# A change to a kernel

A Trainium2 kernel in Tile. Each change is traced through the code before it is run; then its result is given, and at the end why.

## The inputs

From the reference program:

~~~python
D_MODEL = 2048
BATCH = 1
SEQ = 256
DEPTH = 1
CHUNK = 64
Q_BLOCK = 128
EPS = 1e-6
ROPE_THETA = 10000.0
RET_HEADS = 8
RET_QK_DIM = 128
RET_V_DIM = 256
RET_QK_W = RET_HEADS * RET_QK_DIM
RET_V_W = RET_HEADS * RET_V_DIM
MLA_HEADS = 16
Q_LORA = 512
KV_LORA = 512
QK_NOPE = 128
QK_ROPE = 64
V_HEAD = 128
MLA_QK_DIM = QK_NOPE + QK_ROPE
MLA_V_W = MLA_HEADS * V_HEAD
D_FF = 4 * D_MODEL
IN_SPLITS = (RET_QK_W, RET_QK_W, RET_V_W, RET_V_W, Q_LORA, KV_LORA, QK_ROPE, D_MODEL, D_MODEL)
N_IN = sum(IN_SPLITS)
kernel_name = "hybrid_retention_mla_gated_encoder"
_drawn_inputs = setup_inputs
def setup_inputs(seed: int = 0) -> dict:
    key = jax.random.key(seed)
    ks = jax.random.split(key, 20)
    f32 = jnp.float32
    def nrm(k, shape, fan_in):
        return jax.random.normal(k, shape, f32) * (fan_in ** -0.5)
    def gain(k, shape):
        return 1.0 + 0.02 * jax.random.normal(k, shape, f32)
    x = jax.random.normal(ks[0], (BATCH, SEQ, D_MODEL), f32)
    start = jax.random.randint(ks[1], (BATCH, 1), 0, 4096, dtype=jnp.int32)
    positions = (start + jnp.arange(SEQ, dtype=jnp.int32)[None, :]).astype(jnp.int32)
    return {
        "x": x,
        "positions": positions,
        "norm_mix_g": gain(ks[2], (DEPTH, D_MODEL)),
        "w_in": nrm(ks[3], (DEPTH, D_MODEL, N_IN), D_MODEL),
        "ret_norm_g": gain(ks[4], (DEPTH, RET_V_W)),
        "w_ret_o": nrm(ks[5], (DEPTH, RET_V_W, D_MODEL), RET_V_W),
        "q_a_norm_g": gain(ks[6], (DEPTH, Q_LORA)),
        "w_q_b": nrm(ks[7], (DEPTH, Q_LORA, MLA_HEADS * MLA_QK_DIM), Q_LORA),
        "kv_a_norm_g": gain(ks[8], (DEPTH, KV_LORA)),
        "w_kv_b": nrm(ks[9], (DEPTH, KV_LORA, MLA_HEADS * (QK_NOPE + V_HEAD)), KV_LORA),
        "w_mla_o": nrm(ks[10], (DEPTH, MLA_V_W, D_MODEL), MLA_V_W),
        "w_out": nrm(ks[11], (DEPTH, D_MODEL, D_MODEL), D_MODEL),
        "norm_mlp_g": gain(ks[12], (DEPTH, D_MODEL)),
        "w_up": nrm(ks[13], (DEPTH, D_MODEL, D_FF), D_MODEL),
        "w_down": nrm(ks[14], (DEPTH, D_FF, D_MODEL), D_FF),
        "norm_f_g": gain(ks[15], (D_MODEL,)),
    }
def setup_inputs(seed=0):
    import zlib
    import numpy as np
    out = dict(_drawn_inputs(seed))
    spreads = {}
    factors = {'norm_mix_g': 3.887,
     'ret_norm_g': 22.912,
     'q_a_norm_g': 24.533,
     'kv_a_norm_g': 26.908,
     'norm_mlp_g': 12.366,
     'norm_f_g': 20.905}
    for name, (base, spread) in spreads.items():
        noise = np.random.default_rng([zlib.crc32(name.encode()), seed]).standard_normal(out[name].shape)
        drawn = base * np.exp(spread * noise) if base else spread * noise
        out[name] = __import__('jax').numpy.asarray(drawn.astype(out[name].dtype))
    for name, factor in factors.items():
        out[name] = (out[name] * factor).astype(out[name].dtype)
    return out
~~~

## The kernel

This version passes the check below. Parts that the changes do not touch are left out, as marked.

~~~python
import itertools
import math
from contextlib import ExitStack
import numpy as np
import concourse.bass as bass
import concourse.bacc as bacc
import concourse.tile as tile
from concourse import mybir
from concourse._compat import with_exitstack
from concourse.bass_utils import run_bass_kernel_spmd
F32 = mybir.dt.float32
F32R = mybir.dt.float32r
BF16 = mybir.dt.bfloat16
I32 = mybir.dt.int32
AF = mybir.ActivationFunctionType
ALU = mybir.AluOpType
P = 128
S = 256
D = 2048
KT = D // P
LORA = 512
LT = LORA // P
RH = 8
MH = 16
CHUNK = 64
DFF = 8192
FT = DFF // P
SU = 3
SJ = KT // 2
ST = SU * 1024 // P
EARLY, LATE = 6, 2
AHEAD = 4
PAIRED = 6
MAKE = 9, 2 * EARLY + 18
SUMS = (4, 7, 10), (0, 1, 2)
MANUAL = {getattr(mybir.EngineType, n) for n in ('Activation', 'DVE', 'PE', 'SP', 'Pool')}
SSF = 68
DP = FT // 2
KP = KT // 2
XC = 2, 10
# ... lines 41 to 46 stand in the diff
FETCH = 3, 6, 10, 13, 16
KEPT = 3
MORE = 3
EPS = 1e-6
QK_SCALE = float(192.0 ** -0.5)
LOWEST = -3.4e38
WARM = 8
MASKED = -3.0e38
MAGIC = 12582912.0
INV_2PI = float(np.float32(1.0 / (2.0 * math.pi)))
C1 = 6.25
C2 = 17.0 / 512.0
C3 = float(np.float32(2.0 * math.pi - C1 - C2))
PI_F = 3.1415925
V_MIX, V_RET, V_QA, V_KV, V_MLP, V_INV = 0, 16, 32, 36, 40, 56
N_VEC = 60
FIRSTS = 6
XN = (9, 13)
ANGLES = (0,) * 6 + (2,) * 8 + (0, 0)
FILL = 1, 1, 1, 1, 1, 1, 1, 1
LEAD = S + FIRSTS * P
C_ID, C_MASK = 0, 128
N_CONST = 512
def _consts():
    c = np.zeros((P, N_CONST), np.float32)
    c[:, C_ID : C_ID + P] = np.eye(P)
    p = np.arange(P)
    own = np.where(p[None, :] // CHUNK <= p[:, None] // CHUNK, 0.0, MASKED)
    c[:, C_MASK : C_MASK + 128] = own
    c[:, C_MASK + 256 : C_MASK + 384] = own
    return c
def _rope_cols():
    c = np.zeros((P, 4), np.float32)
    p = np.arange(P)
    inv64 = (10000.0 ** (-np.arange(64, dtype=np.float64) / 64)).astype(np.float32)
    inv32 = (10000.0 ** (-np.arange(32, dtype=np.float64) / 32)).astype(np.float32)
    c[:, 0] = np.tile(inv64, 2)
    c[:, 1] = np.tile(inv32, 4)
    c[:, 2] = np.where(p < 64, 1.0, -1.0)
    c[:, 3] = np.where(p % 64 < 32, 1.0, -1.0)
    return c
def _decay():
    lg = np.log(1.0 - 2.0 ** (-5.0 - np.arange(RH)))[None, :, None, None]
    m = np.arange(P)[:, None, None, None]
    n = np.arange(P)[None, None, None, :]
    diag = np.where(
        n // CHUNK < m // CHUNK, 0.0, np.exp(lg * np.abs(n - m))
    )
    diag = np.where(n // CHUNK > m // CHUNK, np.exp(lg * (n - m)), diag)
    off = np.exp(lg * (n + P - m))
    d = np.concatenate([diag, off], axis=2) * 128.0 ** -0.5
    return np.ascontiguousarray(d.reshape(P, RH, 256).astype(np.float32))
@with_exitstack
def block_kernel(ctx: ExitStack, tc: tile.TileContext, A):
    nc = tc.nc
    V, SC, G, PE = nc.vector, nc.scalar, nc.gpsimd, nc.tensor
    act = ctx.enter_context(tc.tile_pool(name="act", bufs=6))
    wp = ctx.enter_context(tc.tile_pool(name="wp", bufs=3))
    cp = ctx.enter_context(tc.tile_pool(name="cp", bufs=1))
    pmm = ctx.enter_context(tc.tile_pool(name="pmm", bufs=4, space=bass.MemoryType.PSUM))
    pat = ctx.enter_context(tc.tile_pool(name="pat", bufs=4, space=bass.MemoryType.PSUM))
    def big(name, dt=F32, shape=(P, KT, S)):
        return act.tile(list(shape), dt, tag="act16", name=name)
    class Pair:
        def __init__(self, name):
            self.t = [big(f"{name}{i}", F32R, (P, KT // 2, 2, S)) for i in range(2)]
        def both(self, k):
            return self.t[k // 8][:, k % 8].rearrange("p j n -> p (j n)")
        def hi(self, k, sl=slice(None)):
            return self.t[k // 8][:, k % 8, 0, sl]
        def lo(self, k, sl=slice(None)):
            return self.t[k // 8][:, k % 8, 1, sl]
        def span(self, k, n):
            b = self.t[k // 8][:, k % 8 : k % 8 + n]
            return b[:, :, 0], b[:, :, 1]
    class Lora:
        def __init__(self, t):
            self.t = t
        def both(self, k):
            return self.t[:, k].rearrange("p j n -> p (j n)")
# ... lines 127 to 130 left out
    def mmps(name):
        return pmm.tile([P, 512], F32, tag="mm", name=name)
    def atps(name):
        return pat.tile([P, 512], F32, tag="at", name=name)
# ... lines 135 to 137 left out
        dt, bufs = (F32, 5) if kind == "raw" else (F32R, 4)
        return wp.tile(shape, dt, tag=kind, bufs=bufs, name=f"{kind}{uid[0]}")
    def weights(src, shape, into=None):
        raw = wtile("raw", shape)
# ... lines 142 to 159 left out
    def t_unit(out, src, x):
        ws = [weights(src[:, half * HK : (half + 1) * HK], [P, HK, P]) for half in range(2)]
        for half, w in enumerate(ws):
            t_pass1(out, w, x, half * HK, HK, half == 0)
        for half, w in enumerate(ws):
            t_pass2(out, w, x, half * HK, HK, half == 1)
    def lora_pair(src, x, spare=False):
        hi, lo = weights(src, [P, 2, LT, P])
        for i in range(2):
            ps = (atps if spare and i else mmps)(f"lt{uid[0]}{i}")
# ... lines 170 to 174 left out
    def n_unit(outs, src, x, k0, nk, start, stop):
        for kh in range(0, nk, 2):
            w = weights(src[:, kh : kh + 2], [P, 2, 512])
            first, last = start and kh == 0, stop and kh == nk - 2
            for t, out in enumerate(outs):
# ... lines 180 to 188 left out
    def combine(pair, j, o, pool=None):
        n = o.shape[1]
        if pool:
            x, q = (
                pool.tile([P, n, 2, 2, P], F32, tag=f"mix{i}", bufs=1, name=f"mix{i}{uid[0]}_{j}") for i in range(2)
            )
            q = q.rearrange("p j k t n -> p j (k t) n")
        else:
            x, q = wtile("raw", [P, n, 2, 2, P]), wtile("raw", [P, n, 4, P])
        hi, lo = pair.span(2 * j, 2 * n)
        V.tensor_tensor(
            out=x.rearrange("p j k t n -> p (j k) (t n)"), in0=hi.bitcast(F32), in1=lo.bitcast(F32), op=ALU.add
        )
        a11, a12, a21, a22 = (x[:, :, k, t] for t in range(2) for k in range(2))
        a2, a5, a6, a4 = (q[:, :, f] for f in range(4))
        yield
        V.tensor_tensor(out=a2, in0=a11, in1=a12, op=ALU.subtract)
        V.tensor_tensor(out=a5, in0=a11, in1=a21, op=ALU.subtract)
        yield
        V.tensor_tensor(out=a6, in0=a2, in1=a21, op=ALU.subtract)
        V.tensor_tensor(out=a4, in0=a6, in1=a22, op=ALU.add)
        yield
        split(o[:, :, 0], o[:, :, 1], q)
    class Combos:
# ... lines 213 to 216 left out
        def make(self, c):
            if c % 2 == 0:
                self.t.append(big(f"{self.name}{c // 2}", F32R, (P, KT // 4, 2, 4, P)))
            return combine(self.pair, 2 * c, self.t[-1][:, c % 2 * 2 : c % 2 * 2 + 2])
# ... lines 221 to 227 left out
    slot = [0]
    env = {}
    def rings(pool, more, sraw, forms, big=None):
        slot[0] = -1
        env.update(pool=pool, more=more, sraw=sraw, forms=forms, big=big)
    def pair(shape):
# ... lines 234 to 237 left out
        if env["big"]:
            t = env["big"][:, slot[0] % (4 + more) - 4]
            n = math.prod(shape[1:])
            return [t[:, i, :n].rearrange("p (a b) -> p a b", a=shape[1]) for i in range(2)]
        return [
            pool.tile(shape, F32R, tag=f"more{kind}", bufs=more, name=f"more{kind}{uid[0]}_{slot[0]}")
            for kind in ("hi", "lo")
        ]
    class Step:
# ... lines 247 to 252 left out
            self.rb = wtile("raw", [P, 2, 512])
# ... lines 254 to 256 left out
                self.ra = wtile("raw", [P, 2, 512])
# ... lines 258 to 274 left out
        def middle(self):
            pass
        def mm(self, part):
            if part == 0 and self.j == 0:
                self.qs.update({f: (mmps if f in (3, 4, 2, 5) else atps)(f"zs{uid[0]}{f}") for f in (3, 4, 2, 5, 6, 1, 7)})
# ... lines 280 to 293 left out
    class Banks:
        def __init__(self, name, half, pairs, steps):
            self.name, self.half, self.q, self.rest = name, half, {}, {}
            self.left = {f: steps for f in range(1, 8)}
            self.left[0] = 0
            for f in ROLE.values():
                self.left[f] += 2 * (pairs - steps)
        def add(self, f, a, w):
            if f not in self.q:
                self.q[f] = (mmps if (f in ROLE.values()) == (self.half == 0) else atps)(f"{self.name}{self.half}{f}")
                start = True
            else:
                start = False
            self.left[f] -= 1
            q, (ah, al), (wh, wl) = self.q[f], a, w
            PE.matmul(q, ah, wh, start=start, stop=False)
            PE.matmul(q, ah, wl, start=False, stop=False)
            PE.matmul(q, al, wh, start=False, stop=self.left[f] == 0)
    class Tokens:
# ... lines 313 to 315 left out
        def load(self):
            pass
# ... lines 318 to 326 left out
    class Eight:
# ... lines 328 to 332 left out
            self.raw[part] = wtile("raw", [P, 2, 512])
            nc.sync.dma_start(self.raw[part], self.src[:, 1:3] if part else self.src[:, 0::3])
        def prep(self, part):
            if part == 0:
                self.h.prep()
            if self.into:
                if part == 0:
                    self.over = big(f"over{uid[0]}", F32R, (P, 2, 2, 2, 512))
# ... lines 341 to 355 left out
        def after(self, part):
            pass
# ... lines 358 to 400 left out
    def stream(parts, after):
        loaded = prepped = 0
        for n, (it, h) in enumerate(parts):
# ... lines 404 to 413 left out
    def product(parts, name, src, x, sets, tmp, at, done, order):
        count = sum(isinstance(p, Seven) for p, h in parts if h == 0)
        for half in range(len(at)):
            banks = Banks(name, half, KP, len(at[half]))
            def end(banks=banks, half=half):
                sums = partial(banks, tmp)
                late = max(at[half]) > KP - 3
                later.extend([d if late else 2 * d + 1, lambda: next(sums)] for d in range(2))
            def last(part, banks=banks, half=half):
                if part:
                    for t in range(2):
                        for c in range(2):
                            later.append([2 * t + c, lambda t=t, c=c: done(banks, t, c, 2 * half + c)])
            s = list(range(len(sets)))[: len(at[half])]
            n = [j for j in order if j not in s]
            for m in range(KP):
                if m in at[half]:
                    j = s.pop(0)
                    st = Seven(banks, src[half, j], Tokens(x, j, sets), count, end if m == max(at[half]) else None)
# ... lines 433 to 500 left out
    x = Pair("x")
# ... lines 502 to 507 left out
    firsts = [(mmps if j < 4 else atps)(f"first{j}") for j in range(FIRSTS)]
# ... lines 509 to 511 left out
    def angles():
        V.tensor_copy(posf, posi)
        yield
        for j, (ang, kk) in enumerate(turned):
            V.tensor_scalar(ang, posf, vec[:, V_INV + j : V_INV + j + 1], None, op0=ALU.mult)
            yield
            for _ in range(2):
# ... lines 519 to 529 left out
    with tc.manual_schedule(engines=MANUAL):
        rows, turning = [], angles()
        def fetch(k):
            t = lead0[:, N_VEC:] if k == 0 else wtile("raw", [P, LEAD])
# ... lines 534 to 538 left out
            rows.append(t)
# ... lines 540 to 543 left out
        for _ in range(WARM):
            PE.matmul(spin, cold[:, :P], cold, start=True, stop=True)
        for k in range(KT):
# ... lines 547 to 571 left out
            for _ in range(ANGLES[k]):
                next(turning, None)
    for _ in turning:
        pass
# ... lines 576 to 592 left out
    def table(j):
# ... lines 594 to 604 left out
        tabs.append((cos, sin))
# ... lines 606 to 621 left out
    qk = big("qk", shape=(P, 2, RH, S))
    class Turned:
# ... lines 624 to 626 left out
            self.raw[part] = wtile("raw", [P, HK, P])
# ... lines 628 to 632 left out
        def mm(self, part):
# ... lines 634 to 638 left out
            if part:
# ... lines 640 to 643 left out
                if i:
                    later.append([1, lambda: rope(qk[:, :, h], vals.pop(h), *tabs[0], 64)])
    vals = {}
    rv = big("rv", shape=(P, 2, D))
    def tokens(out, act):
        def done(banks, t, c, col):
            o = out[:, t, col * 512 : (col + 1) * 512]
            V.tensor_tensor(out=o, in0=banks.q[ROLE[t, c]], in1=banks.rest[t, c], op=ALU.add)
            later.append([1, lambda: SC.activation(o, o, act, scale=rx[:, t : t + 1])])
        return done
    def run(parts, after=lambda n: None):
# ... lines 655 to 658 left out
    def room(name, more, sraw, big=None):
# ... lines 660 to 662 left out
        rings(pool, more, sraw, pool.tile([P, 2, 2, 512], F32, name=f"{name}forms"), big)
        return ctx, pool, tmp
    spare = big("sparea", F32R, (P, 2, 2, 1024))
    sums = big("sumsa", shape=(P, 8, 512))
# ... lines 667 to 670 left out
    product(parts, "rv", A["w_rv"], x, xs, tmp, SEVEN["rv"], tokens(rv, AF.Copy), range(KP))
# ... lines 672 to 674 left out
    def gates(banks, t, c, col):
# ... lines 676 to 679 left out
        later.append([1, lambda: SC.activation(o, o, AF.Silu, scale=rx[:, t : t + 1])])
    product(parts, "rg", A["w_rg_s"], x, xs, tmp, SEVEN["rg"], gates, range(KP))
    making = iter([])
    def after(n):
# ... lines 684 to 688 left out
        if n in XC:
            i = 2 * XC.index(n)
            making = combine(x, i, xc[:, i : min(i + 2, 3)], ip)
        next(making, None)
# ... lines 693 to 696 left out
    ry = Pair("ry")
    def n_cols(name, src, x, c, between=()):
        pss = [mmps(f"{name}{c}{t}") for t in range(2)]
        todo = iter(between)
        for kq in range(4):
            n_unit(pss, src[4 * c + kq], x, 4 * kq, 4, kq == 0, kq == 3)
            fn = next(todo, None)
# ... lines 704 to 707 left out
    def lora_norm(s, parts):
# ... lines 709 to 714 left out
        for i, (t, c0, ps) in enumerate(parts):
# ... lines 716 to 744 left out
    def compress():
        for t in range(2):
            pkv.append([mmps(f"kv{t}"), mmps(f"kw{t}")])
# ... lines 748 to 760 left out
    def queries():
        pcq.extend(atps(f"cq{t}") for t in range(2))
        for k in range(0, KT, 2):
# ... lines 764 to 766 left out
            if k == 2:
                for _ in key_turn():
                    pass
            else:
                next(making, None)
# ... lines 772 to 781 left out
    if True:
        preps, sds, ons = {}, {}, {}
        def ret_gates():
            for g in range(2, RH // 2):
                pss = [mmps(f"rg{g}{t}") for t in range(2)]
# ... lines 787 to 807 left out
        def ret_scores(h):
            q, k = qk[:, 0, h], qk[:, 1, h]
            qs, ks, _, dec = preps[h]
# ... lines 811 to 828 left out
            on = rp.tile([P, 2, S], F32, tag="on", bufs=3, name=f"on{h}")
# ... lines 830 to 858 left out
        gates = itertools.chain(ret_gates(), kvs)
        for h in range(RH):
            next(gates, None)
# ... lines 862 to 866 left out
            for _ in range(FILL[h]):
                next(gates, None)
            ret_values(h)
        next(kvs)
        next(kvs)
        ret_out(RH - 2)
        next(kvs)
        next(kvs)
        ret_out(RH - 1)
        spare = big("spare", F32R, (P, 2, 2, 1024))
        m1 = big("m1", shape=(P, 2, D))
    for _ in range(4):
        next(kvs)
# ... lines 880 to 883 left out
    making = itertools.chain(combine(x, 3, xd, kp), *(combine(ry, j, yc[:, j : j + 1], kp) for j in range(yc.shape[1])))
    for _ in kvs:
        pass
# ... lines 887 to 891 left out
    for _ in making:
        pass
    xs.append(xd[:, 0])
    parts = product([], "gr", A["w_gret"], x, xs, tmp, SEVEN["gr"], tokens(m1, AF.Sigmoid), range(KP))
    def after(n):
# ... lines 897 to 899 left out
        elif n == gm_at:
            cc = big("cc", F32R, shape=(P, 2 * LT, 2, S))
            gm = big("gm", shape=(P, 2, D))
            turning = itertools.chain(lora_turn(1, cns[1]), lora_turn(0, cns[0]))
        if n >= gm_at + 1:
            next(turning, None)
    product(parts, "yr", A["w_ret_o"], ry, [yc[:, i] for i in range(yc.shape[1])], tmp, SEVEN["yr"], gated, range(KP))
    gm_at = len(parts)
    gm = cc = None
    product(
        parts, "gm", A["w_gmla"], x, xs, tmp, SEVEN["gm"], lambda *a: tokens(gm, AF.Sigmoid)(*a), range(KP)
    )
    turning = iter(())
    run(parts, after)
    kctx.close()
    lp.close()
    xctx.close()
    with ExitStack() as mctx:
        mp = mctx.enter_context(tc.tile_pool(name="mp", bufs=1))
        my = Pair("my")
        heads, probs, outs = {}, {}, {}
        vkp = big("vkp", F32R, (P, 8, 512))
        kcross = vkp[:, 4].rearrange("p (j n) -> p j n", j=2)
        kround = vkp[:, 7].rearrange("p (j n) -> p j n", j=2)
        kfull = mp.tile([P, 2, P], F32, name="kfull")
        G.memset(kfull, 0.0)
        sides = [slice(64 * j, 64 * j + 64) for j in range(2)]
        for j, b in enumerate(sides):
            V.tensor_copy(kfull[b, j], kpe[b, :P])
            SC.copy(kround[b, j], kpe[b])
            SC.copy(kcross[b, 1 - j], kpe[b])
        for j, b in enumerate(sides):
            other = sides[1 - j]
            for t in range(2):
                SC.copy(kround[other, j, t * P : (t + 1) * P], kfull[other, j])
            V.tensor_tensor(out=kcross[b, j], in0=kpe[b], in1=kround[b, j].bitcast(F32), op=ALU.subtract)
        def mla_scores(h):
            q0, qs, k0, ks = heads.pop(h)
            pe0, ps = heads[h // 2, "pe"]
            j = h % 2
            pS = atps(f"ms{h}")
            PE.matmul(pS[:, :P], q0, k0, start=True, stop=False)
            PE.matmul(pS[:, :P], pe0[:, :P], kfull[:, j], start=False, stop=True)
            mm3(pS[:, P:384], (qs[:, 0], qs[:, 1]), (ks[:, 0], ks[:, 1]), stop=False)
            PE.matmul(pS[:, P:384], ps[:, j], kcross[:, j], start=False, stop=False)
            PE.matmul(pS[:, P:384], ps[:, j], kround[:, j], start=False, stop=True)
            pr = mp.tile([P, 384], F32, tag="pr", bufs=3, name=f"pr{h}")
            mx = mp.tile([P, 32], F32, tag="mx", bufs=4, name=f"mx{h}")[:, :4]
            parts = (slice(0, P), slice(P, 384))
            for j, sl in enumerate(parts):
                V.tensor_tensor_reduce(
                    pr[:, sl], pS[:, sl], mask[:, sl], QK_SCALE, LOWEST, ALU.add, ALU.max, mx[:, j : j + 1]
                )
            V.tensor_scalar(mx[:, :2], mx[:, :2], -1.0, None, op0=ALU.mult)
            for j, sl in enumerate(parts):
                SC.activation(
                    pr[:, sl], pr[:, sl], AF.Exp, bias=mx[:, j : j + 1],
                    accum_out=mx[:, 2 + j : 3 + j],
                )
            V.reciprocal(mx[:, 2:], mx[:, 2:])
            for j, sl in enumerate(parts):
                SC.activation(pr[:, sl], pr[:, sl], AF.Copy, scale=mx[:, 2 + j : 3 + j])
            probs[h] = pr
        def mla_turn(h):
            pr = probs[h]
            pT = atps(f"mt{h}")
            for b in range(3):
                PE.transpose(pT[:, b * P : (b + 1) * P], pr[:, b * P : (b + 1) * P], ident)
            pt = mp.tile([P, P], F32, tag="pt", bufs=2, name=f"pt{h}")
            SC.copy(pt, pT[:, S:384])
            pp = mp.tile([P, 2, S], F32R, tag="pp", bufs=2, name=f"pp{h}")
            split(pp[:, 0], pp[:, 1], pT[:, :S])
            probs[h] = pt, pp
        def mla_values(h):
            pt, pp = probs.pop(h)
            vs, v1 = heads[h // 4, "v"]
            if h % 2 == 0:
                outs[h // 2] = atps(f"my{h}")
            pm = outs[h // 2]
            o = (h % 2) * S
            es = slice(h % 4 * P, (h % 4 + 1) * P)
            mm3(pm[:, o : o + S], (vs[:, 0, es], vs[:, 1, es]), (pp[:, 0], pp[:, 1]))
            PE.matmul(pm[:, o + P : o + S], v1[:, es], pt, start=False, stop=True, skip_group_check=True)
            if h % 2 == 1:
                pv = outs.pop(h // 2).rearrange("p (j n) -> p j n", j=2)
                split(*my.span(h - 1, 2), pv)
        cq, ckv = Lora(cc[:, :LT]), Lora(cc[:, LT:])
        mg = Pair("mg")
        def mla_projections(g):
            j0 = 2 * (g % 2)
            raw = rope_pool.tile([P, 2, S], F32, tag="val", bufs=2, name=f"raw{g}")
            for i, ps in lora_pair(A["w_qpe"][g // 2, :, j0 : j0 + 2], cq, g == 0):
                join(raw[:, i], ps)
                if i:
                    pe = mp.tile([P, 2, S], F32, tag="pe", bufs=2, name=f"pe{g}")
                    rope(pe, raw, *tabs[1], 32)
                    pes = vkp[:, 5 + g % 2].rearrange("p (i j n) -> p i j n", i=2, j=2)
                    for j, b in enumerate(sides):
                        SC.copy(pes[b, :, j], pe[b, :, P:])
                        V.tensor_tensor(
                            out=pes[sides[1 - j], :, j],
                            in0=pe[b, :, P:],
                            in1=pes[b, :, j].bitcast(F32),
                            op=ALU.subtract,
                        )
                    for n in range(2):
                        heads[2 * g + n, "pe"] = pe[:, n], pes[:, n]
                yield
            for jj in range(2):
                js = slice(2 * jj, 2 * jj + 2)
                qh = []
                for i, ps in lora_pair(A["w_qn"][g, :, js], cq, g == jj == 0):
                    h = 4 * g + 2 * jj + i
                    q0 = mp.tile([P, S], F32, tag="q0", bufs=6, name=f"q0{h}")
                    qs = mp.tile([P, 2, P], F32R, tag="qs", bufs=6, name=f"qs{h}")
                    join(q0, ps)
                    split(qs[:, 0], qs[:, 1], q0[:, P:])
                    qh.append((q0[:, :P], qs))
                    yield
                for i, ps in lora_pair(A["w_kn"][g, :, js], ckv, g == jj == 0):
                    h = 4 * g + 2 * jj + i
                    k0 = mp.tile([P, S], F32, tag="k0", bufs=6, name=f"k0{h}")
                    ks = mp.tile([P, 2, S], F32R, tag="ks", bufs=6, name=f"ks{h}")
                    join(k0, ps)
                    split(ks[:, 0], ks[:, 1], k0)
                    heads[h] = (*qh[i], k0[:, :P], ks)
                    yield
            pss = [mmps(f"v{g}{t}") for t in range(2)]
            for kh in range(2):
                n_unit(pss, A["w_v"][g, :, 2 * kh : 2 * kh + 2], ckv, 2 * kh, 2, kh == 0, kh == 1)
                yield
            vs = vkp[:, 2 * (g % 2) : 2 * (g % 2) + 2]
            split(vs[:, 0], vs[:, 1], pss[0])
# ... lines 1033 to 1048 stand in the diff
        )
        def mla_attention(g):
            plan = {}
            slots = SLOTS[g == 3]
            for fn, when in zip((mla_scores, mla_turn, mla_values), slots):
                for i in range(4):
                    plan.setdefault(when[i], []).append((fn, 4 * g + i))
            for slot in range(max(plan) + 1):
                for fn, h in plan.get(slot, ()):
                    fn(h)
                yield
        def interleave(a, b):
            for _ in a:
                next(b, None)
            for _ in b:
                pass
        for g in range(4):
            interleave(mla_projections(g), mla_attention(g - 1) if g else iter(()))
        interleave(mla_out_begin(), mla_attention(3))
    rctx.close()
    hn = big("hn", shape=(P, 2, D))
    hT = Pair("hT")
    def transposed(name, x, kt, ps):
        pT = ps(name)
        for j in range(2):
            for t in range(2):
                o = j * S + t * P
                PE.transpose(pT[:, o : o + P], x[:, t, (kt + j) * P : (kt + j + 1) * P], ident)
        return pT
    def mlp_turn(c, jj, d, ps=atps):
        kt = 4 * c + 2 * jj
        pT = transposed(f"ht{c}{jj}", hn, kt, ps)
        def cut():
            for j in range(2):
                g = vec[:, V_MLP + kt + j : V_MLP + kt + j + 1]
                split(hT.hi(kt + j), hT.lo(kt + j), pT[:, j * S : (j + 1) * S], scale=g)
        later.append([d, cut])
    def merge_turn(c, jj, ps):
        kt = 4 * c + 2 * jj
        pT = transposed(f"mt{c}{jj}", gm, kt, ps)
        later.append([1, lambda: split(*mg.span(kt, 2), pT.rearrange("p (j n) -> p j n", j=2))])
    zp = ctx.enter_context(tc.tile_pool(name="zp", bufs=1))
    hidd = ctx.enter_context(tc.tile_pool(name="hidd", bufs=1, space=bass.MemoryType.DRAM))
    hc = Combos("hc", hT)
    ssh = cp.tile([P, 2, 4], F32, name="ssh")
    rh2 = cp.tile([P, 2], F32, name="rh2")
    wctx = ExitStack()
# ... lines 1096 to 1102 stand in the diff
    def merged(banks, t, c):
        o = (2 * banks.half + c) * 512
        cs = slice(o, o + 512)
        g, p = gm[:, t, cs], banks.q[ROLE[t, c]]
        if banks.rest:
            r = banks.rest[t, c]
            V.tensor_tensor(out=r, in0=p, in1=r, op=ALU.add)
            p = r
        V.tensor_tensor(out=g, in0=p, in1=g, op=ALU.mult)
        V.tensor_tensor(out=g, in0=g, in1=m1[:, t, cs], op=ALU.add)
    def entry(c, t):
        return hn[:, t, c * 512 : (c + 1) * 512]
    def summed(c, t, ps):
        h = entry(c, t)
        V.tensor_tensor(out=h, in0=ps, in1=h, op=ALU.add)
        later.append([0, lambda: SC.activation(ps, h, AF.Square, accum_out=ssh[:, t, c : c + 1])])
    class Chunk:
        def __init__(self, c, m, outs):
            self.c, self.m, self.outs = c, m, outs
        def load(self, part):
            self.raw = wtile("raw", [P, 2, 512])
            k = self.m % 2 * 2
            nc.sync.dma_start(self.raw, A["w_out"][4 * self.c + self.m // 2][:, k : k + 2])
        def prep(self, part):
            self.w = pair([P, 2, 512])
            split(*self.w, self.raw)
        def mm(self, part):
            c, m, outs = self.c, self.m, self.outs
            if m == 0:
                outs.extend(atps(f"wo{c}{t}") for t in range(2))
            for t in range(2):
                n_tile(outs[t], self.w, mg, t, 2 * m, 2, m == 0, m == 7)
            if m == 7:
                later.extend([t * (c == 0), lambda t=t: summed(c, t, outs[t])] for t in range(2))
    def over(banks):
        def fn(part):
            if part:
                for i, (t, c) in enumerate(((0, 0), (1, 0), (0, 1), (1, 1))):
                    later.append([i, lambda t=t, c=c: merged(banks, t, c)])
        return fn
    def in_pairs(banks, src, x, seq, used, then, over):
        count, steps = sum(k == 7 for k, _ in seq), 0
        for k, j in seq:
            h = Tokens(x, j, used)
            if k == 7:
                steps += 1
                def end():
                    sums = partial(banks, wsums)
                    later.extend([d, lambda: next(sums)] for d in range(2))
                    then()
                it = Seven(banks, src[j], h, steps - 1, end if steps == count else None)
                parts.extend((it, part) for part in range(4))
            else:
                it = Eight(banks, src[j], h)
                parts.extend((it, part) for part in range(2))
# ... lines 1158 to 1172 stand in the diff
        parts.extend((Chunk(c, m, outs), 0) for m in range(8))
    def turned_at(n, c, d, ps=atps):
        for jj in range(2):
            at(n + jj, lambda jj=jj: mlp_turn(c, jj, d, ps))
    wob = Banks("wo", 0, KP, len(FINAL))
    def raised():
        def fn(t):
            for c in range(2):
                h, r = entry(2 + c, t), wob.rest[t, c]
                V.tensor_tensor(out=h, in0=h, in1=r, op=ALU.add)
        later.extend([2 + t, lambda t=t: fn(t)] for t in range(2))
    def ended(part):
        if part:
            for i, (c, t) in enumerate(((0, 0), (0, 1), (1, 0), (1, 1))):
                later.append([i, lambda t=t, c=c: summed(2 + c, t, wob.q[ROLE[t, c]])])
    seq = [(7 if j in FINAL else 8, j) for j in FORDER]
    used = {j: wsets[:, i] for i, j in enumerate(FINAL)}
    def final(seq, then):
        return in_pairs(wob, A["w_out_s"], mg, seq, used, raised, then)
    final(seq[:HEAD], None)
    mid = len(parts)
    chunks(0)
    final(seq[HEAD:], ended)
    at(base + 1, lambda: nc.sync.dma_start(hn, A["x"].rearrange("(t p) d -> p t d", p=P)))
    for i in range(4):
        at(base + 3 + i, lambda i=i: merge_turn(2 + i // 2, i % 2, atps))
    at(base + FSETS, lambda: makings.append(combine(mg, FINAL[0], wsets[:, :2])))
    for jj in range(2):
        at(mid + 9, lambda jj=jj: mlp_turn(0, jj, jj + 1))
    at(base + MAKE0, lambda: makings.append(hc.make(0)))
    last = len(parts)
    chunks(1)
    turned_at(last + 3, 2, 1)
    turned_at(last + 4, 3, 1)
    off = len(parts)
    turned_at(off, 1, 0)
    at(off + 2, lambda: makings.append(hc.make(1)))
    def moments():
        for t in range(2):
            V.reduce_sum(rh2[:, t : t + 1], ssh[:, t], axis=mybir.AxisListType.X)
        V.tensor_scalar(rh2, rh2, 1.0 / D, EPS, op0=ALU.mult, op1=ALU.add)
        V.reciprocal(rh2, rh2)
    at(off + 6, moments)
    hid = [
        hidd.tile([P, 2, S], F32, name=f"hid{i}") if i in WHOLE else hidd.tile([P, 2, 2, S], F32, name=f"hid{i}")
        for i in range(FT // 2)
    ]
    zctx = ExitStack()
    def store(pair, t):
        if pair in WHOLE:
            G.dma_start(hid[pair], t)
            return
        d = zd.tile([P, 2, 2, S], F32R, tag="hd", bufs=3, name=f"hd{pair}")
        SC.copy(d[:, 0], t)
        def rest():
            V.tensor_tensor(out=d[:, 1], in0=t, in1=d[:, 0].bitcast(F32), op=ALU.subtract)
            G.dma_start(hid[pair], d.bitcast(F32))
        later.append([1, rest])
    def held(name):
        return zp.tile([P, 2, S], F32, tag="hs", bufs=5, name=name)
    def square(pair, ps):
        t = held(f"hs{pair}")
        SC.activation(t, ps.rearrange("p (j n) -> p j n", j=2), AF.Relu)
        SC.activation(t, t, AF.Square)
        store(pair, t)
    open_pairs = {}
    class Unit:
        def __init__(self, i, order, between=None):
            self.i, self.order, self.between, self.raw, self.ws = i, order, between, {}, {}
        def load(self, part):
            self.raw[part] = wtile("raw", [P, HK, P])
            k = (part ^ self.order) * HK
            nc.sync.dma_start(self.raw[part], A["w_up"][self.i][:, k : k + HK])
        def prep(self, part):
            hi, lo = pair([P, HK, P])
            split(hi, lo, self.raw.pop(part))
            self.ws[part] = hi, lo
        def mm(self, part):
            if part == 0:
                self.ps = (mmps if self.i < 4 else atps)(f"z{self.i}")
# ... lines 1253 to 1260 left out
        def evict(self):
# ... lines 1262 to 1273 left out
            later.append([2, rest])
# ... lines 1275 to 1284 left out
    def step(u, j, qs):
        def end():
            sums = s_end(qs, zo[:, 0].rearrange("p (t c) n -> p t c n", t=2), zo[:, 1])
            next(sums)
            later.extend([d, lambda: next(sums)] for d in SUMS[u == SU - 1])
# ... lines 1290 to 1294 left out
    def drain(n):
        def fn(part):
            for _ in range(n[part]):
# ... lines 1298 to 1302 left out
    slots = [(u, j, h) for u in range(SU) for j in range(SJ) for h in (1, 3)][:-1]
# ... lines 1304 to 1310 left out
    for u in range(SU):
        qs = {}
        for j in range(SJ):
            st = step(u, j, qs)
            for h in range(4):
                parts.append((st, h))
# ... lines 1317 to 1320 left out
    for n, i in enumerate(range(FT - ST - LATE, FT - ST)):
# ... lines 1322 to 1327 left out
    class Hidden:
# ... lines 1329 to 1342 left out
        def mix(self):
            self.q = None
            if self.j not in sets:
# ... lines 1346 to 1351 left out
                if len(sets) < len(WHOLE) and n % 4 == 0:
                    combs[n // 4] = big(f"comb{n // 4}", F32R, (P, 4, 2, 4, P))
# ... lines 1354 to 1373 left out
    class Kept(Eight):
        def mm(self, part):
            pass
        def narrow(self, t, c):
            last = mmps("dnlast")
# ... lines 1379 to 1394 left out
    def finish(half, t, c, n, lo=0, hi=512):
# ... lines 1396 to 1405 left out
    def placed(seven, at):
        s, n = list(seven), [j for j in (*range(ST // 2, DP), *range(ST // 2)) if j not in seven]
        return [(s if m in at else n).pop(0) for m in range(DP)]
# ... lines 1409 to 1425 left out
    both = [Banks("dn", half, DP, len(at)) for half, at in enumerate(DS)]
    extra = [j for j in range(DP) if j not in WHOLE][: len(DS[1]) - len(WHOLE)]
    again = list(WHOLE)
    for i, j in enumerate(extra):
# ... lines 1430 to 1432 left out
    for half, banks in enumerate(both):
        at = DS[half]
        def end(banks=banks):
# ... lines 1436 to 1439 left out
            later.extend([2 * d + 1, lambda: next(sums)] for d in range(2))
            later.extend([2 * d + 5, lambda d=d: spread(d)] for d in range(2))
        for m, j in enumerate(orders[half]):
# ... lines 1443 to 1446 left out
            if m in at:
                st = Seven(banks, A["w_down"][half, j], Hidden(j), count, end if m == max(at) else None)
                parts += [(st, h) for h in range(4)]
                count += 1
            elif half and m >= DP - KEPT:
                kept.append(Kept(banks, A["w_down"][half, j], Hidden(j), m != DP - 2))
# ... lines 1453 to 1456 left out
    def after(n):
# ... lines 1458 to 1460 left out
        if makings and (n < off + 2 * EARLY or n % 2 == 0):
            if next(makings[0], makings) is makings:
                makings.pop(0)
        if n == off - 1:
            wctx.close()
            zd = zctx.enter_context(tc.tile_pool(name="zd", bufs=1))
            env["forms"] = big("forms", shape=(P, 4, 2, 512))
# ... lines 1468 to 1470 left out
        if n == off + 3:
            keep = hidd.tile([P, 2, D], F32, name="hnkeep")
            SC.dma_start(keep, hn)
            zo = big("zo", shape=(P, 2, 4, 512))
        elif n - off in MAKE:
            makings.append(hc.make(2 + MAKE.index(n - off)))
        at = hooks.get(n, -1)
        if at == 0:
            hn2 = big("hn2", shape=(P, 2, D))
            gt = big("gt", shape=(P, 2, D))
        if 0 <= at < 4:
            t, part = at % 2, slice(at // 2 * 1024, at // 2 * 1024 + 1024)
            nc.sync.dma_start(hn2[:, t, part], keep[:, t, part])
        elif at == 4:
            nc.sync.dma_start(gt[:, 0], A["norm_f_g"].partition_broadcast(P))
        elif at == len(FETCH):
            for t in range(2):
                for c in range(2):
                    def one(t=t, c=c):
                        later.append([1, finish(0, t, c, c)])
                    later.append([2 * t + c, one])
                    later.append([6 + 2 * t + c, lambda t=t, c=c: scale(t, c)])
# ... lines 1493 to 1594 left out
~~~

## The check

Each version is built for the chip and then run in the instruction-level simulator with its race detector on. The run must end, and the outputs must be finite and agree with the reference within bounds. A version can fail by a data race, a semaphore race, a deadlock, NaN or inf, wrong values, a read of memory that it has not written, or a refusal by the build. The simulator fills memory that was never written with NaN and refuses most reads of bytes that still belong to an earlier tile. Tile gives a tile its slot at its first write; tiles of one tag take their slots in the order in which the code first writes them, while other ready work may be reordered; a deadlock over slots is found when the kernel is built.

## Change 1, to the kernel above

~~~diff
--- before.py
+++ after.py
@@ -41,6 +41,7 @@
 EARLIES = 7, 15, 60
 SEVEN = {"rg": ((2, 4, 5),), "rv": ((2, 4, 5), (2, 4, 5)), "gr": ((1, 3, 5, 6), (2, 4, 5)), "yr": ((2, 4, 5), (2, 4, 5)), "gm": ((3, 5, 6), (2, 4, 5))}
 DS = (3, 6, 8, 11, 13, 16, 18, 20, 22, 24, 26), (3, 5, 7, 9, 11, 13, 15, 17, 19, 21, 23, 25, 27)
+MADE, MERGE, MORDER = 2, 3, ((8, 4), (8, 5), (7, 0), (8, 6), (7, 1), (7, 2), (7, 3), (8, 7))
 FINAL, FORDER, FSETS, HEAD, MAKE0 = (4, 5), (0, 1, 2, 3, 6, 4, 5, 7), 8, 3, 35
 WHOLE = (14, 17, 20, 23, 26, 30, 31, 8, 9, 10, 11)
 EVERY = 3
@@ -1033,16 +1034,22 @@
             v1 = mp.tile([P, 512], F32, tag="v1", bufs=2, name=f"v1{g}")
             SC.copy(v1, pss[1])
             heads[g, "v"] = vs, v1
-        mob = [Banks("mo", half, KP, n) for half, n in enumerate((0, 3))]
+        msets = big("msets", F32R, (P, 4, 2, 4, P))
+        mob = [Banks("mo", half, KP, n) for half, n in enumerate((0, 4))]
         def mla_out_begin():
             rings(None, 0, False, None)
+            todo = itertools.chain(*(combine(my, 2 * i, msets[:, 2 * i : 2 * i + 2]) for i in range(2)))
             for j in range(6):
                 d = Eight(mob[0], A["w_mla_o"][0, j], Tokens(my, j, None))
                 for part in range(2):
                     d.load(part)
                     d.prep(part)
                     d.mm(part)
+                    if 2 * j + part >= MADE:
+                        next(todo, None)
                     yield
+            for _ in todo:
+                pass
         SLOTS = (
             ((0, 2, 4, 6), (4, 6, 8, 10), (6, 8, 10, 12)),
             ((0, 1, 2, 3), (4, 5, 7, 8), (6, 7, 9, 10)),
@@ -1096,7 +1103,7 @@
     mw = wctx.enter_context(tc.tile_pool(name="mw", bufs=1))
     wsums = mw.tile([P, 4, 512], F32, name="wsums")
     wforms = mw.tile([P, 2, 2, 512], F32, name="wforms")
-    wsets = mw.tile([P, 3, 2, 4, P], F32R, name="wsets")
+    wsets = mw.tile([P, 2, 2, 4, P], F32R, name="wsets")
     parts, plan, makings = [], {}, []
     def at(n, fn):
         plan.setdefault(n, []).append(fn)
@@ -1158,15 +1165,13 @@
         if over:
             it.after = over
     def mo_half(half, seq):
-        used = [wsets[:, i] for i in range(3)]
+        used = [msets[:, i] for i in range(4)]
         in_pairs(mob[half], A["w_mla_o"][half], my, seq, used, lambda: None, over(mob[half]))
     mo_half(0, ((8, 6), (8, 7)))
-    at(0, lambda: makings.append(combine(my, 0, wsets[:, :2])))
-    at(3, lambda: makings.append(combine(my, 2, wsets[:, 2:])))
     base = len(parts)
-    mo_half(1, ((8, 3), (8, 4), (8, 5), (8, 6), (7, 0), (7, 1), (7, 2), (8, 7)))
+    mo_half(1, MORDER)
     for i in range(4):
-        at(base + 3 + i, lambda i=i: merge_turn(i // 2, i % 2, mmps))
+        at(base + MERGE + i, lambda i=i: merge_turn(i // 2, i % 2, mmps))
     base = len(parts)
     def chunks(c):
         outs = []
~~~

### Trace

1. Hunks in order.
 - Constants: `MADE, MERGE, MORDER = 2, 3, (...)` is new.
 - MLA tail: `msets = big("msets", F32R, (P, 4, 2, 4, P))` joins tag `act16`. The `mob` steps go from (0, 3) to (0, 4). `mla_out_begin` now runs two `combine(my, ...)` generators that use two `raw` tiles each.
 - `wsets` shrinks from 3 to 2 entries.
 - `mo_half`: `used` comes from `msets`, the two `makings` hooks go, the half-1 sequence becomes `MORDER`, and the merge hook offset becomes `MERGE`, still 3.

2. Shape of `msets`: 4·2·4·128·4 B = 16384 B per partition. Default `big` is 16·256·4 = 16384 B, so the tag's slot size does not grow. `mw` loses 2·4·128·4 = 4096 B. No space question remains.

3. Is there an `act16` slot out of 6 when `msets` is first written? During the MLA phase the tag holds `my` (2), `vkp`, `cc`, `gm` and `m1`, which is six. `cc` is read through `cq` and `ckv` in `mla_projections` only, and the loop `for g in range(4)` ends with g = 3 before `interleave(mla_out_begin(), mla_attention(3))`. The first write of `msets` is `split(o[:, :, 0], ...)`, the last segment of a combine. All readers of `cc` are traced before it, so the slot frees without needing anything later.

4. The next `act16` writers are `mg.t[0]`, then `hn`, then `mg.t[1]`. `mg.t[0]` is written by the split after `merge_turn(0, 0, ...)`. By then `vkp` is finished, because `mla_attention(3)` is drained. Live tiles are then `my` (2), `gm`, `m1`, `msets` and `mg.t[0]`: six. `hn` is loaded at `base + 1` with the second base = 4 + 24 = 28, so at 29. All remaining readers of `my` and `msets` lie in parts 0 to 27. The sync queue's DMA for `hn` may wait, but the weight loads for parts up to 27 are in front of it, so nothing it waits for sits behind it. `mg.t[1]` can take another of the freed three. This closes without a cycle.

5. Does `combine` read `my` before it is written? For i = 0, `span(0, 4)` covers k 0..3. For i = 1, j = 2, so `span(4, 4)` covers k 4..7. Both lie in `my.t[0]`. `split(*my.span(h - 1, 2), pv)` writes heads 0..7 in attention groups 0 and 1, finished before `mla_projections(3)` begins. Attention 3 writes k 12..15 in `my.t[1]`, so the two do not overlap. Every byte is written first.

6. Hand run of `todo`. The index 2j + part runs 0..11, and `next` is called from 2 on, ten times. Call 1 gives the sum into x, calls 2 and 3 the differences, call 4 runs the first split and the second generator's first segment, calls 5 and 6 continue, and call 7 runs the second split. Calls 8 to 10 find it empty, and `for _ in todo` does nothing. Both halves of `msets` are written before `mo_half` is reached.

7. `raw` slots there: each combine holds x and q, 2·2·2·128·4 = 4096 B each, the same size as `[P, 2, 512]`. The printed body loads one part, preps it and multiplies it before the next, so about three of five are held at once. The second combine's x is first written after the first's last split of q has been traced. No forward wait appears. The operands of `combine` are SBUF tiles starting at partition 0, so the Vector engine's quadrant rule is not touched.

8. Index agreement: `msets[:, 2 * i : 2 * i + 2]` for i = 0 holds pairs 0 and 1, for i = 1 pairs 2 and 3. `used = [msets[:, i] for i in range(4)]` gives `Tokens(my, j, used)` the set j. `MORDER` has sevens 0, 1, 2, 3 and eights 4, 5, 6, 7: each of KP = 8 pairs exactly once. The remaining `wsets` users take `wsets[:, :2]` and i = 0, 1 over `FINAL = (4, 5)`, which fits two entries.

9. Bank counts: `Banks("mo", 1, 8, 4)` gives `left[f]` = 4 for f 1..7, plus 2·(8 − 4) = 8 on the four ROLE banks, so 12. Half 0 has 16 per ROLE bank for eight Eights, two each; half 1 has four Eights for 8 and four Sevens for 4. Stop lands on the last add. `start` comes from first use of a bank, whichever kind of step is first, and each f has its own bank, so `first_mm`, which the Trainium skill (PSUM page) says clears the bits of the whole bank, harms no other group. `steps == count` puts `end` on (7, 3), with (8, 7) after it to trigger `merged`, so `rest` is filled first, as with the old order's final pair.

10. PSUM slots in the new order. Half 0 is parts 0..3, base = 4. Half 1: (8,4) 4–5, (8,5) 6–7, (7,0) 8–11, (8,6) 12–13, (7,1) 14–17, (7,2) 18–21, (7,3) 22–25, (8,7) 26–27. Formerly the first Seven began at part 12; merge hooks sit at 7, 8, 9, 10. So the Seven's three non-ROLE banks, which for half 1 come from `mmps`, now arrive while `merge_turn` also takes `mmps`. Can four slots deadlock?

11. Half 0's four `mm` banks are released by `merged`, queued with delays 0..3 after part 3, so around part 7 at the latest. The first transpose at 7 reads gm columns 0..511, needing delays 0 and 1; columns 512..1023 at 9 and 10 need delays 2 and 3. Data order holds. After that, three long-lived banks leave one slot for the merge tiles. Each is freed by a split queued with delay 1. If the split of one is traced after the next transpose, five tiles overlap for a moment: the Tensor queue holds at the next transpose until a split completes. That split needs only the earlier transpose and the slot of `mg.t[0]`. For a cycle, a Vector or Scalar instruction ahead of that split would have to need a matmul behind the blocked transpose.

12. The order of `later` against `plan`, and the prep depth, are in left-out lines. In the printed part, Eight preps write ring pairs whose older readers were traced earlier, and `partial` comes only after (7, 3). No printed line makes such a cycle.

13. The `pat` pool: half 1's ROLE banks are first written by (8, 4) at part 4, as by (8, 3) before, after attention 3 is traced. They stay four until `merged`; no `atps` is taken meanwhile by the merge hooks, which pass `mmps`. `chunks(0)` and later `atps` turns come after part 27. Nothing moves here.

14. Weighing: every data dependency, index, count and space item closes. The riskiest new access is the Seven's banks beside the merge transposes in `mmps`; it closes on `later.append([1, lambda: split(*mg.span(kt, 2), ...)])`, which frees each bank without needing later Tensor work. The riskiest new buffer, `msets`, closes on `interleave(mla_out_begin(), mla_attention(3))` coming after the last use of `cc`. The forecast is a pass, with a slot deadlock as the remaining doubt.

Verdict before the run: it passes the check (chance of passing: 77 in 100).

### Result

The version deadlocked.

~~~text
DeadlockException: Deadlock detected!
Tile raw800_7442 (needed by I-7443, InstDMACopy from kernel.py::335) is waiting for a slot of tag 'raw' of pool 'wp' (bufs=5); all of that tag's slots are held by raw779_7247, raw784_7318, raw789_7377, raw796_7421, raw799_7433.
Tile mt11_7302 (needed by I-7303, InstMatmult from kernel.py::1083) is waiting for a slot of tag 'mm' of pool 'pmm' (bufs=4); all of that tag's slots are held by mo12_7273, mo13_7255, mo15_7277, mo16_7295.
If the tiles on a line above must be live at the same time, raise bufs= for their tag or give some of them another tag.
  line 1596, in kernel: with tile.TileContext(nc, schedule_with_timeline_sim=True) as tc:
~~~

## Trying a fix

The second line names `mt11`, that is `merge_turn(1, 1, mmps)`: it waits for tag `mm`, whose four slots `mo12`, `mo13`, `mo15` and `mo16` hold. These are half 1's banks outside `ROLE`: four, where steps 10 and 11 count three. They stay until `partial`, queued by `end` on (7, 3), whose matmuls come behind `mt11`. `MORDER` set this off: (7, 0) now covers parts 8 to 11, while `mt11` is hooked at 4 + 3 + 3 = 10. The stalled `raw` load is likely a consequence. A repair must put the fourth turn before the fourth bank. Moving (8, 6) ahead of (7, 0) starts the Sevens at part 10; lowering `MERGE` to 2 would leave the last turn beside three banks.

~~~diff
--- before.py
+++ after.py
@@ -42,5 +42,5 @@
 SEVEN = {"rg": ((2, 4, 5),), "rv": ((2, 4, 5), (2, 4, 5)), "gr": ((1, 3, 5, 6), (2, 4, 5)), "yr": ((2, 4, 5), (2, 4, 5)), "gm": ((3, 5, 6), (2, 4, 5))}
 DS = (3, 6, 8, 11, 13, 16, 18, 20, 22, 24, 26), (3, 5, 7, 9, 11, 13, 15, 17, 19, 21, 23, 25, 27)
-MADE, MERGE, MORDER = 2, 3, ((8, 4), (8, 5), (7, 0), (8, 6), (7, 1), (7, 2), (7, 3), (8, 7))
+MADE, MERGE, MORDER = 2, 3, ((8, 4), (8, 5), (8, 6), (7, 0), (7, 1), (7, 2), (7, 3), (8, 7))
 FINAL, FORDER, FSETS, HEAD, MAKE0 = (4, 5), (0, 1, 2, 3, 6, 4, 5, 7), 8, 3, 35
 WHOLE = (14, 17, 20, 23, 26, 30, 31, 8, 9, 10, 11)
~~~

The turns stay at parts 7 to 10, and the Sevens' parts become 10 to 25, so `mt11` meets only the first part's banks; the message's numbers suggest one, `mo13`. Later banks wait only for splits of turns already issued. Pair counts, `left` totals and the closing (8, 7) stay the same. The new risk is four Sevens in a row for the `raw` slots and ring pairs, or a second fault that the stall hid; three in a row already stood there. Chance of passing: 82 in 100.

The patched version passed the check.

The run confirms that the new order of `MORDER` clears both waits; it was not run on a chip. The patch cures the fault and gives up part of the earlier start: the first Seven moves from part 8 to 10, against 12 before the change. "A repair must" is too strong: a turn written after the banks are released also fits. The banks per part, for `mo13` and for `MERGE` at 2, are guesses at left-out lines. That `partial` frees the four banks, and that the Tensor engine keeps the written order here, also rests on left-out lines, though the message fits both.

## Why change 1 failed

A tag with `bufs=4` cannot serve a short-lived tile while four accumulation banks hold it and their release lies behind that tile on the Tensor queue. The rule follows from `mmps`, `Banks.add` and slots given at the first write. Before the change, four Eights came first in half 1, so the last merge hook, at part 10, lay ahead of the first Seven, at part 12.

On a chip. The build stops while the instructions are being ordered, so no program exists and nothing reaches a chip.

The trace in hindsight. Step 10 asked the right question but already wrote "the Seven's three non-ROLE banks", and step 11 closed it on the same wrong count: "three long-lived banks leave one slot for the merge tiles". The three fits seven forms less four `ROLE` values, all taken from 1..7. The printed `self.left[0] = 0`, beside `{f: steps for f in range(1, 8)}`, points to bank 0 as a `ROLE` bank that only Eights use (`ROLE` itself is left out), which leaves four forms and no slot.

Step 9 carries the same slip: "12" holds for three `ROLE` banks, while bank 0 counts 2·(8 − 4) = 8. Its conclusion about `stop` still stands. In step 11 the first turn reads `gm` columns 0..255, not 0..511, and the turn at part 8 reads 256..511; the delays it names still hold.

Step 12 looked only for the cycle that step 11 described, so its "No printed line makes such a cycle" did not reach this fault. Step 14's claims, that every count item closes and that the Seven's banks beside the merge transposes close on `later.append([1, lambda: split(*mg.span(kt, 2), ...)])`, fall with step 11. A split cannot help a merge tile that never gets its slot. Step 11's condition for a cycle was too narrow: no Vector or Scalar instruction ahead of the split is needed once the four banks themselves wait for matmuls behind the transpose.

To carry over. When a reorder moves long-lived banks and short-lived tiles of one tag against each other, count exactly the banks that come from that tag against its `bufs`. Where they can fill it, check that every short-lived tile of the tag is first written before the last of those banks, with a release that needs nothing behind that bank, or after one of the banks is released.
